# A change to a kernel

A Trainium2 kernel in raw Bass. Each change is traced through the code before it is run; then its result is given, and at the end why.

## The inputs

From the reference program:

~~~python
D_MODEL = 1024
BATCH = 1
SEQ = 512
DEPTH = 2
GRID_W = 64
CTX_LEN = 256
D_SSM = 512
D_FNET = 512
SSM_GROUP = 16
N_SSM_GROUPS = D_SSM // SSM_GROUP
STATE = 64
N_FNET_HEADS = 4
FNET_HEAD = D_FNET // N_FNET_HEADS
D_FF = 2816
N_MOD = 9
EPS = 1e-6
DT_MIN = 1e-3
DT_MAX = 1e-1
POS_BASE = 10000.0
kernel_name = "hybrid_s5_fnet_macaron_adaln_block"
_drawn_inputs = setup_inputs
def setup_inputs(seed: int = 0) -> dict:
    key = jax.random.key(seed)
    ks = jax.random.split(key, 24)
    f32 = jnp.float32
    D = D_MODEL
    G, P, H = N_SSM_GROUPS, STATE, SSM_GROUP
    nrm = lambda k, shape, s: jax.random.normal(k, shape, f32) * s
    n_idx = jnp.arange(P, dtype=f32)
    return {
        "x": nrm(ks[0], (BATCH, SEQ, D), 1.0),
        "c": nrm(ks[1], (BATCH, D), 1.0),
        "ctx": nrm(ks[2], (BATCH, CTX_LEN, D), 1.0),
        "c_ctx": nrm(ks[3], (D,), 1.0),
        "w_ada": nrm(ks[4], (DEPTH, D, N_MOD * D), 0.5 * D ** -0.5),
        "b_ada": nrm(ks[5], (DEPTH, N_MOD * D), 0.01),
        "norm_g": 1.0 + nrm(ks[6], (DEPTH, 6, D), 0.02),
        "ffn1_gu": nrm(ks[7], (DEPTH, D, 2 * D_FF), D ** -0.5),
        "ffn1_down": nrm(ks[8], (DEPTH, D_FF, D), D_FF ** -0.5),
        "ffn2_gu": nrm(ks[9], (DEPTH, D, 2 * D_FF), D ** -0.5),
        "ffn2_down": nrm(ks[10], (DEPTH, D_FF, D), D_FF ** -0.5),
        "w_in": nrm(ks[11], (DEPTH, D, D_SSM + D_FNET), D ** -0.5),
        "w_out": nrm(ks[12], (DEPTH, D_SSM + D_FNET, D), (D_SSM + D_FNET) ** -0.5),
        "ssm_lam_re": -0.5 + nrm(ks[13], (DEPTH, 2, G, P), 0.01),
        "ssm_lam_im": math.pi * n_idx + nrm(ks[14], (DEPTH, 2, G, P), 0.01),
        "ssm_log_dt": jax.random.uniform(ks[15], (DEPTH, 2, G), f32, math.log(DT_MIN), math.log(DT_MAX)),
        "ssm_b_re": nrm(ks[16], (DEPTH, 2, G, P, H), (2 * H) ** -0.5),
        "ssm_b_im": nrm(ks[17], (DEPTH, 2, G, P, H), (2 * H) ** -0.5),
        "ssm_c_re": nrm(ks[18], (DEPTH, 2, G, H, P), 2 ** -0.5),
        "ssm_c_im": nrm(ks[19], (DEPTH, 2, G, H, P), 2 ** -0.5),
        "ssm_d": nrm(ks[20], (DEPTH, D_SSM), 1.0),
        "w_glu": nrm(ks[21], (DEPTH, D_SSM, D_SSM), D_SSM ** -0.5),
        "w_fmix": nrm(ks[22], (DEPTH, N_FNET_HEADS, FNET_HEAD, FNET_HEAD), FNET_HEAD ** -0.5),
    }
def setup_inputs(seed=0):
    import zlib
    import numpy as np
    out = dict(_drawn_inputs(seed))
    spreads = {}
    factors = {'b_ada': 3.746, 'norm_g': 4.388, 'ssm_lam_re': 8.0}
    for name, (base, spread) in spreads.items():
        noise = np.random.default_rng([zlib.crc32(name.encode()), seed]).standard_normal(out[name].shape)
        drawn = base * np.exp(spread * noise) if base else spread * noise
        out[name] = __import__('jax').numpy.asarray(drawn.astype(out[name].dtype))
    for name, factor in factors.items():
        out[name] = (out[name] * factor).astype(out[name].dtype)
    return out
~~~

## The kernel

This version passes the check below. Parts that the changes do not touch are left out, as marked.

~~~python
import math
from contextlib import ExitStack
import numpy as np
import concourse.bass as bass
from concourse import mybir
DEPTH, D, SEQ, CTX = 2, 1024, 512, 256
TOK = SEQ + CTX
FF = 2816
KC = D // 128
FC = FF // 128
NMOD = 9
EPS = 1e-6
# ... lines 13 to 27 left out
RAW_SLOTS, SPLIT_SLOTS = 3, 3
# ... lines 29 to 40 left out
def build(nc, x, c, ctx_in, c_ctx, w_ada, b_ada, norm_g, ffn1_gu, ffn1_down, ffn2_gu, ffn2_down, w_in, w_out,
# ... lines 42 to 55 left out
    raw = sb("raw", [128, RAW_SLOTS, 1024], 72)
    wH = sb("wH", [128, SPLIT_SLOTS, 1024], 88, f32r)
    wL = sb("wL", [128, SPLIT_SLOTS, 1024], 100, f32r)
# ... lines 59 to 163 left out
    raw_ready = [sem(f"raw_ready{i}") for i in range(RAW_SLOTS)]
    w_hi = sem("w_hi")
    w_lo = sem("w_lo")
# ... lines 167 to 282 left out
    made = {"ffn": 0, "mix": 0, "post": 0, "pre": 0, "gen": 0, "spill": 0}
# ... lines 284 to 291 left out
    def make_ffn(tag, layer, gu, down, tok0, ride0, gen):
        nonlocal unit
        F = Section("ffn", FFN_COUNTS)
        F.tag, F.layer, F.tok0, F.ride0, F.base = tag, layer, tok0, ride0, unit
        unit += 6 * (FC // 2)
        F.late = [unit + 2]
# ... lines 298 to 307 left out
    def make_norm(layer, k, tok0, weight, S=None):
        N = Section("post", {})
        N.ctx_nth = N.nth
        N.has_next = True
        N.spill = S.spill if S else None
        N.layer, N.k, N.tok0, N.weight = layer, k, tok0, weight
        return N
    def make_pre(layer, k, tok0):
        N = Section("pre", {})
        N.ctx_nth = N.nth
        N.layer, N.k, N.tok0, N.sq = layer, k, tok0, sq
        N.banks = (6, 7)
        return N
    def make_mixer(tag, layer, gen):
# ... lines 322 to 325 left out
        M.late = [unit + 2]
# ... lines 327 to 330 left out
        M.tok0 = CTX if layer == DEPTH - 1 else 0
# ... lines 332 to 349 left out
    for p, pre, N in zip(plan, pres, [None] + [p[2] for p in plan]):
        p[1].pre = pre
        p[1].post = p[2]
        p[1].next = p[3]
        p[2].has_next = p[3] is not None
        pre.after = N
    NU = unit
# ... lines 357 to 369 left out
    def load_unit(sp, n, src):
        if n >= RAW_SLOTS:
            sp.wait_ge(w_lo, n - RAW_SLOTS + 1)
        dst = raw[:, n % RAW_SLOTS, :]
        if len(src.shape) == 3:
            dst = dst.rearrange("p (k c) -> p k c", k=src.shape[1])
        sp.dma_start(dst, src).then_inc(raw_ready[n % RAW_SLOTS], 16)
    def split_hi(act, n):
        if n >= NU:
            return
        act.wait_ge(raw_ready[n % RAW_SLOTS], 16 * (n // RAW_SLOTS + 1))
        if n >= SPLIT_SLOTS:
            act.wait_ge(w_used, n - SPLIT_SLOTS + 1)
        nc.scalar.activation(wH[:, n % SPLIT_SLOTS, :], raw[:, n % RAW_SLOTS, :], ACT.Copy).then_inc(w_hi, 1)
    def split_lo(dve, n):
        if n >= NU:
            return
        dve.wait_ge(w_hi, n + 1)
        nc.vector.tensor_tensor(wL[:, n % SPLIT_SLOTS, :], raw[:, n % RAW_SLOTS, :],
                                wH[:, n % SPLIT_SLOTS, :].bitcast(f32), ALU.subtract).then_inc(w_lo, 1)
# ... lines 390 to 396 left out
    def project(tok0, slot, wpairs, xh, xl, shift=0):
# ... lines 398 to 402 left out
    def wtile(n, cols=128):
        s = n % SPLIT_SLOTS
        return (wH[:, s, :].rearrange("p (k c) -> p k c", c=cols), wL[:, s, :].rearrange("p (k c) -> p k c", c=cols))
    def first_groups(pe, base, count, pre, between=None, cw_ready=None):
# ... lines 407 to 409 left out
        for k, u in order:
            if u == 0:
                pe.wait_ge(h_lo, KC * pre.nth + k + 1)
            if k == 0:
                pe.wait_ge(w_lo, base + u + 1)
# ... lines 415 to 467 left out
        before = STEPS * ((R - FIRST_RIDES) // 2)
# ... lines 469 to 583 left out
    def square_sums(pe, S, m, t0, t1, first=False, last=False):
        return row_sums(pe, 7, sq[:, m, :], t0, t1, first, last, statP[:, m, :])
    def last_chunks(pe, S, moving, first):
# ... lines 587 to 592 left out
        for m in range(first, KC - 2):
            pe.wait_ge(w_lo, S.wide + m // 2 + 1)
            last_wait(pe, S, m)
            signal(last_part(pe, S, m, moving, range(HC), (0, 1)), m)
            while S.next and m >= 2 and summed < m:
                pe.wait_ge(sq_y, KC * S.post.nth + summed + 1)
                square_sums(pe, S, summed, S.tok0, TOK, summed == 0)
                summed += 1
        pe.wait_ge(w_lo, S.wide + HC)
# ... lines 602 to 623 left out
    def ffn_tensor(pe, F, pre):
        def gate_up(i, g, ride):
# ... lines 626 to 630 left out
            pe.wait_ge(w_lo, n + 1)
            wh, wl = wtile(n)
            project(F.tok0, tile_slot(F, g), [(wh[:, k, :], wl[:, k, :]) for k in range(KC)], hH, hL).then_inc(w_used, 1)
        def down(i, g, p, between=None):
            n = F.base + i
            pe.wait_ge(w_lo, n + 2)
# ... lines 637 to 650 left out
        def last_down():
# ... lines 652 to 654 left out
            pe.wait_ge(w_lo, F.wide + 1)
# ... lines 656 to 769 left out
    def ffn_vector(dve, F):
        if F.ride0 == FIRST_RIDES + FFN_RIDES:
            make_fold(dve, F.ride0)
        def up(i, g, f):
# ... lines 774 to 780 left out
            split_lo(dve, F.base + i + 3)
            dve.wait_ge(mid_hi, F.n0["mid_hi"] + f + 1)
            nc.vector.tensor_tensor(midL[:, f % 4, F.tok0:TOK], midF[:, f % 2, F.tok0:TOK],
                                    midH[:, f % 4, F.tok0:TOK].bitcast(f32), ALU.subtract).then_inc(mid_lo, 1)
        def down(i, g, p, ride=None, following=None):
# ... lines 786 to 801 left out
            split_lo(dve, F.base + i + 3)
            split_lo(dve, F.base + i + 4)
        for j in range(2):
            if F.ride0 is not None and F.gen:
                ada_steps(dve, F.ride0, j * KC, (j + 1) * KC)
            split_lo(dve, F.base + 2 * j + 3)
# ... lines 808 to 810 left out
        for s in range(NPH - 1):
# ... lines 812 to 814 left out
            for j in range(2):
# ... lines 816 to 820 left out
                split_lo(dve, F.base + i + 3)
# ... lines 822 to 829 left out
    def last_adds(dve, S, ride=None):
        coef_post(dve, S.post)
        if S.next:
            coef_pre(dve, S.next)
            wait_back(dve, S.post)
# ... lines 835 to 838 left out
        for m in range(KC if S.tok0 else KC - 2):
# ... lines 840 to 856 left out
            if m % 2 and m < KC - 1:
                split_lo(dve, S.wide + 3 + m // 2)
        if S.tok0 == 0:
            for m in (KC - 2, KC - 1):
                add_first_half(dve, S, m, last_slot(S, m))
                dve.wait_ge(half_read, 2 * S.post.nth + m - (KC - 2) + 1)
# ... lines 863 to 870 left out
    def add_first_half(dve, S, m, slot):
        dve.wait_ge(half_ps, 2 * S.post.nth + m - (KC - 2) + 1)
# ... lines 873 to 960 left out
    def gen_pool(pool, F):
        l, S = F.layer, F.gen
# ... lines 963 to 974 left out
        for a, b, o, op in ((0, 1, BbR, ALU.subtract), (1, 0, BbI, ALU.add)):
# ... lines 976 to 996 left out
        def state_in(i):
# ... lines 998 to 1002 left out
            spread(gV, (BbR, BbI), k0, k1, d * NPAIR + q * QP, (ALU.subtract, ALU.add), v_made)
        def state_out(i):
# ... lines 1005 to 1017 left out
            spread(gW, (CTr, CTi), k0, k1, d * NPAIR + q * QP, (ALU.add, ALU.subtract), w_made)
# ... lines 1019 to 1025 left out
            at = strip[:, :, 112:128]
            plink(pool, tt(at, at, dterm[:], ALU.add))
            for p in range(QP):
                pool.dma_start(strip_d[l, q].rearrange("h (g w) -> h g w", g=QG)[:, 2 * p:2 * p + 2, :],
                               strip[32 * p:32 * p + GH]).then_inc(strip_store, 16)
        def phases(i):
            q, d = divmod(i, 2)
            if i == 0:
                pool.wait_ge(ada_turned, FIRST_RIDES)
            if i:
                pool.wait_ge(e_store, S.n0["e_store"] + 16 * i)
            plink(pool, nc.gpsimd.memset(EG[:, 0, :, 0:1], 1.0))
            plink(pool, nc.gpsimd.memset(EG[:, 1, :, 0:1], 0.0))
            t0 = d * NPAIR + q * QP
            for j in range(NPIV):
                n = 1 << j
                w = min(n, NCH - n)
                er, ei = EG[:, 0, :, 0:w], EG[:, 1, :, 0:w]
                pr, pi = (x[:, t0:t0 + QP].unsqueeze(2).broadcast_to([128, QP, w]) for x in level(j))
                a, b = et[:, 0, :, 0:w], et[:, 1, :, 0:w]
                plink(pool, tt(a, er, pr, ALU.mult))
                plink(pool, tt(b, ei, pi, ALU.mult))
                plink(pool, tt(EG[:, 0, :, n:n + w], a, b, ALU.subtract))
                plink(pool, tt(a, er, pi, ALU.mult))
                plink(pool, tt(b, ei, pr, ALU.mult))
                plink(pool, tt(EG[:, 1, :, n:n + w], a, b, ALU.add))
            pool.dma_start(piece_of(E_d, l, i, NCH), EG[:]).then_inc(e_store, 16)
        def pivots():
            for j in range(NPIV - 1):
                (a, b), (na, nb) = level(j), level(j + 1)
                plink(pool, tt(pt[:, 0], a, a, ALU.mult))
                plink(pool, tt(pt[:, 1], b, b, ALU.mult))
                plink(pool, tt(pt[:, 2], pt[:, 0], pt[:, 1], ALU.subtract))
                plink(pool, tt(pt[:, 0], a, b, ALU.mult))
                plink(pool, tt(pt[:, 3], pt[:, 0], pt[:, 0], ALU.add))
                plink(pool, tt(pt[:, 0], pt[:, 2], pt[:, 2], ALU.mult))
                plink(pool, tt(pt[:, 1], pt[:, 3], pt[:, 3], ALU.mult))
                plink(pool, tt(pt[:, 0], pt[:, 0], pt[:, 1], ALU.add))
                plink(pool, nc.gpsimd.tensor_scalar(pt[:, 0], pt[:, 0], -0.5, 1.5, ALU.mult, ALU.add))
                plink(pool, tt(na, pt[:, 2], pt[:, 0], ALU.mult))
                plink(pool, tt(nb, pt[:, 3], pt[:, 0], ALU.mult))
        for i in range(PIECES):
            state_in(i)
            if i and i % 2 == 0:
                skip_lag(i // 2 - 1)
            state_out(i)
            if i == 0:
                pivots()
            phases(i)
        skip_lag(HC - 1)
        pool.wait_ge(vt_store, S.n0["vt_store"] + 16 * PIECES)
        pool.wait_ge(w_store, S.n0["w_store"] + 16 * PIECES)
        pool.wait_ge(strip_store, S.n0["strip_store"] + 16 * QP * HC)
        reload_x(pool)
    def y_ready(eng, S, m):
        eng.wait_ge(S.read, S.read0 + m + 1)
    def add_squares(pool, N, S):
        if S.next:
            return
        for m in range(1, KC - 2):
            pool.wait_ge(sq_y, KC * N.nth + m + 1)
            ins = nc.gpsimd.tensor_tensor(sumY[:, N.tok0:TOK], (sq[:, 0] if m == 1 else sumY)[:, N.tok0:TOK],
                                          sq[:, m, N.tok0:TOK], ALU.add)
            if m < KC - 3:
                plink(pool, ins)
        ins.then_inc(sum_y, 1)
    LAST_POOL = KC // 2
    def wait_x(eng, N, m):
        if not N.has_next and m >= LAST_POOL:
            eng.wait_ge(x_last, m - LAST_POOL + 1)
        elif N.has_next and m:
            eng.wait_ge(x_added[m - 1], 16 * (N.nth + 1))
        else:
            eng.wait_ge(x_new, N.nth + m + 1)
    def wait_all_x(eng, N):
        for m in range(KC):
            wait_x(eng, N, m)
    def add_to_x(eng, engine, N, m, done):
        engine.tensor_tensor(xT[:, m, N.tok0:TOK], xT[:, m, N.tok0:TOK], yT[:, m, N.tok0:TOK], ALU.add)\
            .then_inc(done, 1)
# ... lines 1106 to 1112 stand in the diff
                pool.wait_ge(y_norm, KC * N.nth + m + 1)
                add_to_x(pool, nc.gpsimd, N, m, x_new)
            return
        for m in range(1, KC):
            pool.wait_ge(y_norm, KC * N.nth + m + 1)
            pool.dma_start(xT[:, m, N.tok0:TOK], yT[:, m, N.tok0:TOK], accum_op=ALU.add).then_inc(x_added[m - 1], 16)
    def row_sums(pe, bank, squares, t0, t1, first, last, weights=None):
        blocks = squares.rearrange("p (b q i) -> p q b i", q=4, i=32)
        b0, b1 = t0 // 128, t1 // 128
        for q in range(4):
            ins = nc.tensor.matmul(ps[32 * q:32 * q + 32, bank, 32 * b0:32 * b1],
                                   ones[:, 0:1].broadcast_to([128, 32]) if weights is None else weights,
                                   blocks[:, q, b0:b1, :], start=first, stop=last)
        return ins
    def columns(dve, bank, tok0, dst):
        b = tok0 // 128
        return nc.vector.tensor_reduce(dst[:, b:6], ps[:, bank, 32 * b:192].rearrange("p (b i) -> p b i", i=32),
                                       mybir.AxisListType.X, ALU.max, apply_transpose=True)
    def spread_matmuls(pe, bank_ctx, bank_lat, tok0, columns, done, done_ctx):
        for b in range(tok0 // 128, TOK // 128):
            bank, col = (bank_ctx, b * 128) if b < 2 else (bank_lat, b * 128 - CTX)
            ins = nc.tensor.matmul(ps[:, bank, col:col + 128], columns[:, b:b + 1].broadcast_to([128, 128]), ident[:],
                                   start=True, stop=True)
            if b == 1:
                ins.then_inc(done_ctx, 1)
        ins.then_inc(done, 1)
    def keep_clock(pe, count):
        for _ in range(count):
            nc.tensor.matmul(ps[:, 1, 0:128], ident[:], ident[:], start=True, stop=True)
    def end_sums(pe, N, S):
        bank = 2 * last_slot(S, 5)
        pe.wait_ge(sq_y, KC * N.nth + 6)
        pe.wait_ge(sum_y, 1)
        row_sums(pe, bank, sumY[:], N.tok0, TOK, True, False)
        for m in (KC - 2, KC - 1):
            pe.wait_ge(sq_y, KC * N.nth + m + 1)
            ins = row_sums(pe, bank, sq[:, m, :], N.tok0, TOK, False, m == KC - 1)
        ins.then_inc(ss_y, 1)
        keep_clock(pe, 3)
        pe.wait_ge(rs_y, N.nth + 1)
        spread_matmuls(pe, 2, 3, N.tok0, rstd, bc_y, bc_y_ctx)
        keep_clock(pe, 10)
        wait_x(pe, N, 0)
        keep_clock(pe, 3)
    def post_tensor(pe, N, S):
        if S.next is None:
            end_sums(pe, N, S)
            return
        nxt = S.next
        pe.wait_ge(sq_y, KC * N.nth + KC - 2)
        square_sums(pe, S, KC - 3, N.tok0, TOK)
        if N.tok0 == 0:
            for m in (KC - 2, KC - 1):
                pe.wait_ge(sq_half, 2 * N.nth + m - (KC - 2) + 1)
                square_sums(pe, S, m, 0, HALF)
        for m in (KC - 2, KC - 1):
            pe.wait_ge(sq_y, KC * N.nth + m + 1)
            ins = square_sums(pe, S, m, N.tok0 or HALF, TOK, False, m == KC - 1)
        ins.then_inc(ss_y, 1)
        for m in (0, KC - 2, KC - 1):
            ins = cross_sums(pe, S, m)
        ins.then_inc(ss_x, 1)
        pe.wait_ge(rs_y, N.nth + 1)
        spread_matmuls(pe, 4, 5, N.tok0, rstd, bc_y, bc_y_ctx)
        keep_clock(pe, 2)
        pre_spread(pe, nxt)
        if S.tag.startswith("f1"):
            head_weights(pe, S.gen)
        keep_clock(pe, 3)
        pe.wait_ge(h_tmp, KC * nxt.nth + 1)
        keep_clock(pe, 2)
        pe.wait_ge(h_hi, KC * nxt.nth + 1)
        keep_clock(pe, 2)
    def pre_tensor(pe, N):
        for m in range(KC):
            pe.wait_ge(sq_x, KC * N.nth + m + 1)
            ins = row_sums(pe, N.banks[0], N.sq[:, m, :], N.tok0, TOK, m == 0, m == KC - 1)
        ins.then_inc(ss_x, 1)
    def pre_spread(pe, N):
        pe.wait_ge(rs_x, N.nth + 1)
# ... lines 1193 to 1214 left out
    def cross_count(S, m):
        return (KC - CROSS_SUMMED + 1) * S.post.nth + max(0, m - CROSS_SUMMED + 1) + 1
# ... lines 1217 to 1230 left out
    def post_scalar(act, N, S):
        root(act, rstd[:], turnedY[:, :, 0] if S.next else rstd[:], N.tok0, cols_y, N.nth + 1, sd_y)
        for n in S.late:
# ... lines 1234 to 1244 left out
    def add_shift(act, N, first=0, last=KC):
# ... lines 1246 to 1271 left out
    def coef_pre(dve, N, first=0, last=KC):
# ... lines 1273 to 1297 left out
        dsync(dve)
        dlink(dve, nc.vector.tensor_tensor(x, x, d, ALU.add))
        dve.wait_ge(ss_x, N.nth + 2)
        columns(dve, 6, N.tok0, cross).then_inc(cols_x, 1)
        dve.wait_ge(cols_x, N.nth + 2)
        dsync(dve)
        dlink(dve, nc.vector.scalar_tensor_tensor(d, c, 2.0, r, ALU.mult, ALU.mult))
        dsync(dve)
        dlink(dve, nc.vector.tensor_tensor(x, x, d, ALU.add))
        dsync(dve)
        nc.vector.tensor_scalar(x, x, 0.0, None, ALU.max).then_inc(sum_x, 1)
    def post_vector(dve, N, S):
        dve.wait_ge(ss_y, N.nth + 1)
        b = N.tok0 // 128
        if S.next:
            nc.vector.transpose(turnedY[:, b:6].rearrange("p b i -> p (b i)"), ps[:, 7, 32 * b:192]).then_inc(cols_y, 1)
        else:
            columns(dve, 2 * last_slot(S, 5), N.tok0, rstd).then_inc(cols_y, 1)
        dve.wait_ge(sd_y, N.nth + 1)
        nc.vector.reciprocal(rstd[:, b:6], rstd[:, b:6]).then_inc(rs_y, 1)
        if S.next:
            new_sums(dve, N, S)
        else:
            wait_back(dve, N)
            dve.wait_ge(bc_y, N.nth + 1)
            dsync(dve)
            for m in range(KC):
                scale_y(dve, N, m)
            for m in range(LAST_POOL, KC):
                dve.wait_ge(y_norm, KC * N.nth + m + 1)
                add_to_x(dve, nc.vector, N, m, x_last)
    def flip_rows(dve, N):
        dve.wait_ge(ss_x, N.nth + 1)
        columns(dve, N.banks[0], N.tok0, sumX).then_inc(cols_x, 1)
    def inverse_x(dve, N):
        dve.wait_ge(sd_x, N.nth + 1)
        b = N.tok0 // 128
        nc.vector.reciprocal(rstdX[:, b:6], rstdX[:, b:6]).then_inc(rs_x, 1)
    LATE_COEFS = {4: (5, 7), 7: (6, 8)}
    def scaled(N, m, t0, t1, v):
        return nc.vector.scalar_tensor_tensor(tmpN[:, m % 2, t0:t1], xT[:, m, t0:t1], coefA[:, m, v:v + 1],
                                              seg_ps(*N.banks, v), ALU.mult, ALU.mult)
    def low(m, t0, t1, v):
        return nc.vector.scalar_tensor_tensor(hL[:, m, t0:t1], tmpN[:, m % 2, t0:t1], coefS[:, m, v:v + 1],
                                              hH[:, m, t0:t1].bitcast(f32), ALU.add, ALU.subtract)
    def rest(dve, N, m):
        dve.wait_ge(h_hi, KC * N.nth + m + 1)
        for t0, t1, v in token_segments(N.tok0):
            ins = low(m, t0, t1, v)
        ins.then_inc(h_lo, 1)
    def first_vector(dve, N):
        dve.wait_ge(bc_x_ctx, N.nth + 1)
        dsync(dve)
        c, l = token_segments(0)
        scaled(N, 0, *c).then_inc(h_tmp_ctx, 1)
        dve.wait_ge(bc_x, N.nth + 1)
        scaled(N, 0, *l).then_inc(h_tmp, 1)
        dve.wait_ge(h_hi_ctx, N.nth + 1)
        low(0, *c)
        scaled(N, 1, *c)
        dve.wait_ge(h_hi, KC * N.nth + 1)
        low(0, *l).then_inc(h_lo, 1)
        scaled(N, 1, *l).then_inc(h_tmp, 1)
        for m in range(2, KC):
            if m in LATE_COEFS:
                dve.wait_ge(ada_taken, LATE_COEFS[m][0])
                coef_pre(dve, N, m, LATE_COEFS[m][1])
                dsync(dve)
            dve.wait_ge(h_lo, KC * N.nth + m - 1)
            for t0, t1, v in token_segments(0):
                ins = scaled(N, m, t0, t1, v)
            ins.then_inc(h_tmp, 1)
            rest(dve, N, m - 1)
        rest(dve, N, KC - 1)
    def joined_chunk(dve, post, N, m, ahead):
        dve.wait_ge(h_lo, KC * N.nth + m - 1 if m >= 2 else KC * N.nth + 1)
        wait_x(dve, post, m)
        for t0, t1, v in token_segments(N.tok0):
            ins = scaled(N, m, t0, t1, v)
        ins.then_inc(h_tmp, 1)
# ... lines 1378 to 1384 stand in the diff
        dlink(dve, scale_part(post, 0, *c, seg_ps(4, 5, CTXV)))
        inverse_x(dve, N)
        dve.wait_ge(bc_y, post.nth + 1)
        scale_part(post, 0, *l, seg_ps(4, 5, LAT)).then_inc(y_norm, 1)
        dsync(dve)
        dlink(dve, add_part(*c[:2]))
        dve.wait_ge(y_norm, KC * post.nth + 1)
        add_part(*l[:2]).then_inc(x_new, 1)
        dve.wait_ge(bc_x_ctx, N.nth + 1)
        dsync(dve)
        scaled(N, 0, *c).then_inc(h_tmp_ctx, 1)
        dve.wait_ge(row_y, post.nth + 1)
        scale_y(dve, post, 1)
        dve.wait_ge(bc_x, N.nth + 1)
        wait_x(dve, post, 0)
        scaled(N, 0, *l).then_inc(h_tmp, 1)
        scale_y(dve, post, 2)
        dve.wait_ge(h_hi_ctx, N.nth + 1)
# ... lines 1403 to 1413 stand in the diff
        dsync(dve)
        scale_part(post, 0, *l, seg_ps(4, 5, LAT)).then_inc(y_norm, 1)
        dve.wait_ge(y_norm, KC * post.nth + 1)
        add_part(*l[:2]).then_inc(x_new, 1)
        dve.wait_ge(row_y, post.nth + 1)
        scale_y(dve, post, 1)
        dve.wait_ge(bc_x, N.nth + 1)
        wait_x(dve, post, 0)
        scaled(N, 0, *l).then_inc(h_tmp, 1)
# ... lines 1423 to 1430 stand in the diff
        return t[layer, q].rearrange("p (a t c) -> p a t c", a=2, t=QT, c=n)
    OUT_SLOTS = (0, 1, 2, 3)
    CTXR, LAT0, LATR = CTX // 2, CTX + 1, CTX + 1 + SEQ // 2
    MID_CTX, MID_LAT = CTX, TOK + 1
    def load_waits(sp, S):
        sp.wait_ge(vt_store, S.n0["vt_store"] + 16 * PIECES)
        sp.wait_ge(w_store, S.n0["w_store"] + 16 * PIECES)
        sp.wait_ge(strip_store, S.n0["strip_store"] + 16 * QP * HC)
    def mix_sync(sp, M, pre):
        l = M.layer
        wi = w_in[l].rearrange("(k p) n -> p k n", p=128)
        wg = w_glu[l].rearrange("(k p) n -> p k n", p=128)
        wo = w_out[l].rearrange("(k p) n -> p k n", p=128)
        wide = [slice(j * 256, (j + 1) * 256) for j in range(4)]
        units = [wi[:, :, m * 128:(m + 1) * 128] for m in range(8)]
        units += [wo[:, HC:, wide[j]] for j in range(3)] + [wg[:, :, wide[j]] for j in range(2)] + [wo[:, HC:, wide[3]]]
        units += [wo[:, 0:HC, wide[j]] for j in range(4)]
        def load_units(first, last):
            for i in range(first, last):
                load_unit(sp, M.base + i, units[i])
        def load_states(q):
            sp.dma_start(VTs[q % 2][:], quarter_scratch(VT_d, l, q, 128)).then_inc(set_v[q % 2], 16)
        def load_phases(q):
            sp.dma_start(Es[q % 2][:], quarter_scratch(E_d, l, q, NCH)).then_inc(set_e[q % 2], 16)
        def load_chunks(q):
            uv = u_d[l, q].rearrange("(g h) (t c) -> t h g c", g=QG, t=T8)
            sp.wait_ge(u_store[q % 2], M.n0[f"u_store{q % 2}"] + 16 * (q // 2 + 1))
            for t in range(T8):
                sp.dma_start(UC[q][t * GH:(t + 1) * GH, :, :], uv[t]).then_inc(set_u[q], 16)
        def load_outputs(q):
            sp.dma_start(Ws[q][:], quarter_scratch(W_d, l, q, 128)).then_inc(set_c[q], 16)
            sv = strip_d[l, q].rearrange("h (g w) -> h g w", w=STRIP)
            for t in range(T8):
                sp.dma_start(Tz[q][t * GH:(t + 1) * GH, :, :], sv[:, :, (T8 - 1 - t) * GH:(T8 - 1 - t) * GH + 128])\
                    .then_inc(set_c[q], 16)
        def load_y(q):
            sp.wait_ge(y_store[q % 2], M.n0[f"y_store{q % 2}"] + 16 * (q // 2 + 1))
            T = TOK - M.tok0
            yv = y_d[l, q].rearrange("(t h) (g c) -> g h t c", t=T8, g=QG)
            for g in range(QG):
                sp.dma_start(G[g * GH:(g + 1) * GH, q, 0:T].rearrange("h (t c) -> h t c", t=T8),
                             yv[g][:, :, M.c0:NCH]).then_inc(y_back[q], 16)
        load_units(0, RAW_SLOTS)
        load_waits(sp, M.gen)
        sp.wait_ge(w_used, M.base)
        load_units(RAW_SLOTS, 5)
        sp.wait_ge(h_lo, KC * pre.nth + 5)
        load_states(0)
        load_states(1)
        load_phases(0)
        sp.wait_ge(h_lo, KC * pre.nth + KC)
        load_phases(1)
        load_units(5, 7)
        load_chunks(0)
        load_chunks(1)
        sp.wait_ge(b_ps, M.n0["b_ps"] + 1)
        load_states(2)
        load_chunks(2)
        load_units(7, 8)
        load_chunks(3)
        sp.wait_ge(b_ps, M.n0["b_ps"] + 2)
        load_states(3)
        sp.wait_ge(states, M.n0["states"] + 1)
        sp.wait_ge(states_im, M.n0["states_im"] + 1)
        load_phases(2)
        sp.wait_ge(w_used, M.base + 8)
        sp.dma_start(seqCS[:], dft_lat[:, :, 0:2, :].rearrange("a p j t -> p a j t")).then_inc(dft, 16)
        sp.dma_start(ctxCS[:], dft_ctx[:, :, 0, :]).then_inc(dft, 16)
        load_outputs(0)
        sp.wait_ge(states, M.n0["states"] + 2)
        sp.wait_ge(states_im, M.n0["states_im"] + 2)
        load_phases(3)
        for q in range(1, HC - 1):
            load_outputs(q)
        sp.wait_ge(y_ps, M.n0["y_ps"] + 1)
        load_units(8, 11)
        sp.wait_ge(states, M.n0["states"] + HC)
        sp.wait_ge(states_im, M.n0["states_im"] + HC)
        load_outputs(HC - 1)
        for q in range(HC - 1):
# ... lines 1511 to 1553 left out
    def mix_tensor(pe, M, pre):
        l, tok0, c0 = M.layer, M.tok0, M.c0
        first_groups(pe, M.base, 3, pre, None, M.gen.n0["cw"] + 1)
        def proj(m):
            pe.wait_ge(proj_read, M.n0["proj_read"] + m - 1)
            pe.wait_ge(w_lo, M.base + m + 1)
# ... lines 1560 to 1659 left out
        def fourier_half(m):
# ... lines 1661 to 1668 left out
            pe.wait_ge(w_lo, M.base + n + 1)
# ... lines 1670 to 1674 left out
        def gate(m):
# ... lines 1676 to 1679 left out
            pe.wait_ge(w_lo, M.base + n + 1)
# ... lines 1681 to 1693 left out
        pe.wait_ge(w_lo, M.wide + 1)
# ... lines 1695 to 1728 left out
        l, tok0, c0 = M.layer, M.tok0, M.c0
# ... lines 1730 to 1884 left out
    def mix_vector(dve, M, pre):
        l, tok0, c0 = M.layer, M.tok0, M.c0
# ... lines 1887 to 1889 left out
        for i in range(RAW_SLOTS, 7):
            split_lo(dve, M.base + i)
# ... lines 1892 to 1899 left out
        def turn(q):
# ... lines 1901 to 1913 left out
            tt(zc[:], zc[:], zr, ALU.subtract).then_inc(turned, 1)
# ... lines 1915 to 1928 left out
        def turn_back(q):
# ... lines 1930 to 1935 left out
            for d, j0, j1, cols in segs:
                ts = slice(d * QP, (d + 1) * QP)
                ins = tt(SR[q][:, ts, cols], za[:, ts, j0:j1], zc[:, ts, j0:j1], ALU.subtract)
# ... lines 1939 to 1942 left out
        def fourier_rest(n):
            dve.wait_ge(f_hi, M.n0["f_hi"] + n + 1)
            for t0, t1, v in token_segments(tok0):
                for odd in range(2):
                    at = slice(t0 + odd, t1, 2)
                    ins = nc.vector.scalar_tensor_tensor(hL[:, HC + n, at], token_ps(M, n, v)[:, odd::2],
                                                         pm[:, v, odd, n:n + 1], hH[:, HC + n, at].bitcast(f32), ALU.add,
                                                         ALU.subtract)
            ins.then_inc(f_lo, 1)
        for q in range(HC):
            turn(q)
            if q == 0:
                split_lo(dve, M.base + 7)
# ... lines 1956 to 1962 left out
        for i in range(8, 11):
            split_lo(dve, M.base + i)
        fourier_rest(HC - 1)
        def rest_g(m):
            dve.wait_ge(g_hi, M.n0["g_hi"] + m + 1)
            tt(hL[:, m, tok0:TOK], G[:, m, 0:T], hH[:, m, tok0:TOK].bitcast(f32), ALU.subtract).then_inc(g_lo, 1)
# ... lines 1969 to 1971 left out
        def cat_rest(m):
            dve.wait_ge(cat_hi, M.n0["cat_hi"] + m + 1)
            tt(by_chunk(hL, m, tok0), zt[:, m, 0:T].rearrange("p (t c) -> p t c", t=T8),
               by_chunk(hH, m, tok0).bitcast(f32), ALU.subtract).then_inc(cat_lo, 1)
        rest_g(0)
        rest_g(1)
        split_lo(dve, M.base + 11)
        rest_g(2)
        split_lo(dve, M.base + 12)
        rest_g(3)
        split_lo(dve, M.base + 13)
        times_gate(0)
        times_gate(1)
        split_lo(dve, M.base + 14)
        times_gate(2)
        times_gate(3)
        split_lo(dve, M.base + 15)
        for m in range(HC):
            cat_rest(m)
        split_lo(dve, M.base + 16)
# ... lines 1992 to 2106 left out
    def start_vector(dve):
# ... lines 2108 to 2131 left out
        d(ts_(lt[:, 1, :], lt[:, 1, :], MAGIC, None, ALU.subtract))
# ... lines 2133 to 2147 left out
        def product(o_r, o_i, ar, ai, br, bi):
# ... lines 2149 to 2152 left out
            dlink(dve, tt(o_r, t0, t1, ALU.subtract))
# ... lines 2154 to 2161 left out
        for n in range(2):
            split_lo(dve, n)
# ... lines 2164 to 2167 left out
        split_lo(dve, 2)
# ... lines 2169 to 2174 left out
        d(nc.vector.reciprocal(lt[:, 11, :], t0))
        dlink(dve, ts_(lt[:, 12, :], li, -1.0, None, ALU.mult))
        dsync(dve)
        product(lt[:, 13, :], lt[:, 14, :], lt[:, 10, :], LkI[:, 1, :], lr, lt[:, 12, :])
        dlink(dve, tt(cfR[:], lt[:, 13, :], lt[:, 11, :], ALU.mult))
        dlink(dve, tt(cfI[:], lt[:, 14, :], lt[:, 11, :], ALU.mult))
        product(lt[:, 13, :], lt[:, 14, :], cs, sn, cs, sn)
        product(lt[:, 15, :], lt[:, 16, :], lt[:, 13, :], lt[:, 14, :], lt[:, 13, :], lt[:, 14, :])
        product(lt[:, 13, :], lt[:, 14, :], lt[:, 15, :], lt[:, 16, :], lt[:, 15, :], lt[:, 16, :])
        dlink(dve, tt(t0, lt[:, 13, :], lt[:, 13, :], ALU.mult))
        d(tt(t1, lt[:, 14, :], lt[:, 14, :], ALU.mult))
        d(tt(t0, t0, t1, ALU.add))
        d(ts_(t0, t0, -0.5, 1.5, ALU.mult, ALU.add))
        dlink(dve, tt(P8R[:], lt[:, 13, :], t0, ALU.mult))
        tt(P8I[:], lt[:, 14, :], t0, ALU.mult).then_inc(s_pow, 1)
    def end_tensor(pe, N):
        wait_all_x(pe, N)
        for b in range(4):
            if b >= 2:
                pe.wait_ge(s_ocp, b - 1)
            for m in range(KC):
                bank = 4 + 2 * (b % 2) + m // 4
                ins = nc.tensor.transpose(ps[:, bank, (m % 4) * 128:(m % 4) * 128 + 128],
                                          xT[:, m, CTX + b * 128:CTX + (b + 1) * 128], ident[:])
            ins.then_inc(s_ops, 1)
    def end_scalar(act, N):
        for b in range(4):
            act.wait_ge(s_ops, b + 1)
            bank = 4 + 2 * (b % 2)
            nc.scalar.activation(ostage[:, b, :], ps[:, bank:bank + 2, :].rearrange("p b c -> p (b c)"), ACT.Copy)\
                .then_inc(s_ocp, 1)
    def end_sync(sp):
        for b in range(4):
            sp.wait_ge(s_ocp, b + 1)
            sp.dma_start(out[0, b * 128:(b + 1) * 128, :], ostage[:, b, :]).then_inc(s_out, 16)
        sp.wait_ge(s_out, 64)
    with stack:
        block = stack.enter_context(nc.Block())
        @block.sync
        def _(sp):
            start_sync(sp)
            for (kind, S, _, _), pre in zip(plan, pres):
                (ffn_sync if kind == "ffn" else lambda e, s: mix_sync(e, s, pre))(sp, S)
            end_sync(sp)
        @block.gpsimd
        def _(pool):
            start_pool(pool)
            for (kind, S, N, nxt), pre in zip(plan, pres):
                if kind == "mix":
                    mix_pool(pool, S, pre)
                elif S.gen:
                    gen_pool(pool, S)
                add_squares(pool, N, S)
                post_pool(pool, N, S)
        @block.tensor
        def _(pe):
            start_tensor(pe)
            for (kind, S, N, nxt), pre in zip(plan, pres):
                (ffn_tensor if kind == "ffn" else mix_tensor)(pe, S, pre)
                post_tensor(pe, N, S)
            end_tensor(pe, plan[-1][2])
        @block.scalar
        def _(act):
            start_scalar(act)
            for kind, S, N, nxt in plan:
                (ffn_scalar if kind == "ffn" else mix_scalar)(act, S, N)
                post_scalar(act, N, S)
                if nxt:
                    add_shift(act, nxt, 0, 1)
                    if S.tag.startswith("f1"):
                        take_head_weights(act, S.gen)
                    add_shift(act, nxt, 1, KC)
            end_scalar(act, plan[-1][2])
        @block.vector
        def _(dve):
            start_vector(dve)
            for (kind, S, N, nxt), pre in zip(plan, pres):
                if kind == "ffn":
                    ffn_vector(dve, S)
                else:
# ... lines 2255 to 2261 stand in the diff
def shape_tables():
    quarter = D // 4
    omega = (np.float32(1.0) / (np.float32(10000.0) ** (np.arange(quarter, dtype=np.float32) / np.float32(quarter))))
    omega = omega.astype(np.float32)
    def code(n):
        ang = (np.arange(n, dtype=np.float32)[:, None] * omega[None, :]).astype(np.float32)
        enc = np.concatenate([np.sin(ang), np.cos(ang)], axis=-1).astype(np.float32)
        return np.ascontiguousarray(enc.T.reshape(4, 128, n).transpose(1, 0, 2))
    def dft(n):
        a = np.outer(np.arange(n), np.arange(n)) % n * (2 * np.pi / n)
        return np.cos(a) / np.sqrt(n), np.sin(a) / np.sqrt(n)
    def rows(m):
        n = m.shape[0]
        return m.reshape(n // 128, 128, n).transpose(1, 0, 2)
    cl, sl = dft(SEQ)
    cc, sc = dft(CTX)
    ch, sh = dft(128)
    lat = np.stack([rows(cl), rows(-sl)])
    cx = np.stack([rows(cc), rows(-sc)], axis=1)
    hd = np.stack([ch, sh], axis=1)
    return {"pos_row": code(SEQ // GRID_W), "pos_col": code(GRID_W), "dft_lat": lat, "dft_ctx": cx, "dft_head": hd}
def kernel(**inputs):
    import concourse.bacc as bacc
    from concourse.bass_utils import run_bass_kernel_spmd
    nc = bacc.Bacc("TRN2", target_bir_lowering=False, num_devices=1)
    arrays, args = {}, []
    tables = {k: np.ascontiguousarray(v, dtype=np.float32) for k, v in shape_tables().items()}
    for name in _INS + list(tables):
        a = np.ascontiguousarray(inputs[name]) if name in _INS else tables[name]
        arrays[f"in_{name}_dram"] = a
        args.append(nc.dram_tensor(f"in_{name}_dram", a.shape, mybir.dt.from_np(a.dtype), kind="ExternalInput").ap())
    args.append(nc.dram_tensor("out_0_dram", (1, SEQ, D), f32, kind="ExternalOutput").ap())
    build(nc, *args)
    r = run_bass_kernel_spmd(nc, [arrays], core_ids=[0])
    return r.results[0]["out_0_dram"]
~~~

## The check

Each version is built for the chip and then run in the instruction-level simulator with its race detector on. The run must end, and the outputs must be finite and agree with the reference within bounds. A version can fail by a data race, a semaphore race, a deadlock, NaN or inf, wrong values, a read of memory that it has not written, or a refusal by the build. The simulator fills memory that was never written with NaN and refuses most reads of bytes that still belong to an earlier tile. The race detector takes semaphore waits and drains, with what follows from them, as order. Queue order serves between TensorE's matmuls and transposes, except in the row-tile case below; on another engine it does not order a compute instruction's write after an earlier compute instruction's read, whatever the distance. It also counts as data races, when nothing orders them, two engines on one PSUM bank and 32-partition quadrant, reads included; two matmuls from different row tiles of one tiling mode into one bank and quadrant; and two Pool instructions in which different Q7 cores both read or both write the same 16 partitions, the cores being counted from each operand's start partition. A wait on an engine's compute instruction covers its earlier compute instructions. Most reads of SBUF or PSUM bytes last written under another tensor's name are refused, padding included.

## Change 1, to the kernel above

~~~diff
--- before.py
+++ after.py
@@ -1106,7 +1106,15 @@
     def wait_back(eng, N):
         if N.spill:
             eng.wait_ge(x_back, 16 * N.spill)
+    def late_lo(pool, n):
+        if n >= NU:
+            return
+        pool.wait_ge(w_hi, n + 1)
+        nc.gpsimd.tensor_tensor(wL[:, n % SPLIT_SLOTS, :], raw[:, n % RAW_SLOTS, :],
+                                wH[:, n % SPLIT_SLOTS, :].bitcast(f32), ALU.subtract).then_inc(w_lo, 1)
     def post_pool(pool, N, S):
+        for n in S.late:
+            late_lo(pool, n)
         wait_back(pool, N)
         if not N.has_next:
             for m in range(LAST_POOL):
@@ -1378,7 +1386,7 @@
         if m + ahead < KC:
             scale_y(dve, post, m + ahead)
         rest(dve, N, m)
-    def joined_vector(dve, post, N, late):
+    def joined_vector(dve, post, N):
         c, l = token_segments(0)
         dve.wait_ge(bc_y_ctx, post.ctx_nth + 1)
         dsync(dve)
@@ -1403,11 +1411,9 @@
         low(0, *c)
         dve.wait_ge(h_hi, KC * N.nth + 1)
         low(0, *l).then_inc(h_lo, 1)
-        for n in late:
-            split_lo(dve, n)
         for m in range(1, KC):
             joined_chunk(dve, post, N, m, 2)
-    def joined_vector_latent(dve, post, N, late):
+    def joined_vector_latent(dve, post, N):
         l = token_segments(N.tok0)[0]
         inverse_x(dve, N)
         dve.wait_ge(bc_y, post.nth + 1)
@@ -1423,8 +1429,6 @@
         scale_y(dve, post, 2)
         rest(dve, N, 0)
         scale_y(dve, post, 3)
-        for n in late:
-            split_lo(dve, n)
         for m in range(1, KC):
             joined_chunk(dve, post, N, m, 3)
     def quarter_scratch(t, layer, q, n):
@@ -2255,7 +2259,7 @@
                     mix_vector(dve, S, pre)
                 post_vector(dve, N, S)
                 if nxt:
-                    (joined_vector_latent if nxt.tok0 else joined_vector)(dve, N, nxt, S.late)
+                    (joined_vector_latent if nxt.tok0 else joined_vector)(dve, N, nxt)
 _INS = ['x', 'c', 'ctx', 'c_ctx', 'w_ada', 'b_ada', 'norm_g', 'ffn1_gu', 'ffn1_down', 'ffn2_gu', 'ffn2_down',
         'w_in', 'w_out', 'ssm_lam_re', 'ssm_lam_im', 'ssm_log_dt', 'ssm_b_re', 'ssm_b_im', 'ssm_c_re', 'ssm_c_im',
         'ssm_d', 'w_glu', 'w_fmix']
~~~

### Trace

**Step 1. Hunks in order.**
- 1106: adds `late_lo(pool, n)`, a Pool `tensor_tensor` reading `raw[n%3]` and `wH[n%3]`, writing `wL[n%3]`, waiting on `w_hi`, incrementing `w_lo`. `post_pool` calls it for `S.late` before `wait_back`.
- 1378: `joined_vector` loses its `late` argument.
- 1403: `joined_vector` loses its `split_lo(dve, n)` loop; `joined_vector_latent` loses the argument.
- 1423: `joined_vector_latent` loses its loop.
- 2255: the call drops `S.late`.

**Step 2. Which unit moves, and is each unit still split once?** `F.late = [unit + 2]` and `M.late = [unit + 2]` are set after `unit` advanced (the FFN line is printed), so late is the third unit of the next section. A mixer has 8+3+2+1+4 = 18 units with the wide ones at 14 to 17. `mix_vector` ends with `split_lo(dve, M.base + 16)`. `last_adds` then does `S.wide + 3 + m // 2` for m = 1, 3, 5, which is base+17, +18, +19. The late unit is base+20, and the next section begins at its own base+3: `range(RAW_SLOTS, 7)` in a mixer, `F.base + 2 * j + 3` in an FFN. Call the late unit n. DVE makes n-2 and n-1, Pool makes n, DVE makes n+1. Counts stay whole. In the last section n >= NU, so `late_lo` returns.

**Step 3. Operands.** All three are SBUF tiles of [128, 1024] starting at partition 0, so Pool never meets PSUM, which the Trainium skill's GPSIMD page forbids it. Subtract is an ordinary elementwise operation that page places on the cores. The output is `f32r`, as on Vector; whether the builder treats a Pool producer of f32r differently is not stated by the Trainium skill. No printed line shows a refusal.

**Step 4. Data order into the Pool instruction.** `pool.wait_ge(w_hi, n + 1)` covers the ACT write of `wH[n%3]`. ACT itself waited `raw_ready`, so the load of raw is ordered too. The old reader of `wL[n%3]` is TensorE on unit n-3; `split_hi` waits `w_used >= n - 2`, which is that unit's use, so the write is ordered after the read through ACT. The DVE write of that slot came before TensorE's use. No open path here.

**Step 5. Data order out of it.** The load of n+3 into the same raw slot waits `w_lo >= n + 1`. `split_hi(n+3)` waits that load and `w_used >= n + 1`, and TensorE uses unit n behind a `w_lo >= n + 1` wait. `split_lo(n+3)` follows by `w_hi`. These all hold provided that value n+1 of `w_lo` cannot be reached without Pool's increment. That is the next question.

**Step 6. Two engines now increment `w_lo`: can Pool go before DVE's n-1?** The load of n only needs `w_lo >= n - 2`, and `w_used >= n - 2` does not by itself need DVE's split of n-1. However, `post_scalar` begins with `root(act, ..., cols_y, N.nth + 1, sd_y)` and only then reaches `for n in S.late:`. `cols_y` is incremented by DVE in `post_vector`, after `last_adds`, where unit n-1 was split at m = 5. A wait on that later DVE instruction covers the earlier split. With ACT's split of n after it, `w_hi >= n + 1` on Pool stands behind DVE's increment n. The bodies of `root` and of the loop are left out; the printed arguments give this order.

**Step 7. Can DVE's n+1 go before Pool's n?** This matters: DVE no longer issues both. `split_lo(n+1)` waits `w_hi >= n + 2`; ACT's `split_hi(n+1)` waits `w_used >= n - 1`, meaning TensorE finished unit n-2, the section's first. For a mixer, `first_groups(pe, M.base, 3, ...)` handles three units, with `if k == 0: pe.wait_ge(w_lo, base + u + 1)`. Its `if u == 0` wait on each h chunk points to k outside and u inside: (0,0), (0,1), (0,2), (1,0) and so on. The wait at (0,2) is `w_lo >= base + 3`, which is n+1, and unit 0 finishes only at (7,0). So the chain is Pool's increment, TensorE's wait, `w_used`, ACT, `w_hi`, DVE n+1. It is not circular, since DVE n+1 cannot supply the count that TensorE is waiting for.

**Step 8. The same for an FFN.** The `first_groups` call and the list `order` are left out. With count 3 the chain is that of step 7. With count 2 it would be missing, and the remaining path would be `x_added`: Pool's accumulating DMAs come after `late_lo` on its queue, and DVE waits for them in `joined_chunk` before `split_lo(base+3)`. A DMA's completion need not prove an earlier Pool compute instruction finished, so that path alone would be weak. Splitting exactly three units before each section, with three slots, fits count 3, but the lines are unseen.

**Step 9. Could Pool's new wait lock the machine?** Pool now stops at `w_hi >= n + 1` before issuing the DMAs that signal `x_added`. ACT needs `cols_y`, the load, and `w_used >= n - 2`. `cols_y` needs DVE's `ss_y`, from TensorE, none of it behind this post's accumulates. When the next section is a mixer, SP issues `load_units(0, RAW_SLOTS)` before any other wait of that section; `n` waits for `w_lo >= n - 2`, a DVE increment. In the removed DVE place the same `w_hi` wait stood before `joined_chunk(1)`, that is before the first wait on `x_added[0]` in `joined_chunk`, so on the DVE side late already had to be ready without that accumulate. When the section has a generator, `reload_x` is queued ahead of `post_pool`, so `x_back`, which DVE's `last_adds` waits for, is already under way. `add_squares` runs only without a next section. No cycle found.

**Step 10. Waits lost with the removed loops.** After removal, `low(0, *l).then_inc(h_lo, 1)` is followed by `joined_chunk(1)`, which waits `h_lo >= KC * N.nth + 1` and `wait_x`. The lost `w_hi` wait guarded only the removed splits' own accesses to `wH`, raw and `wL`. `scaled(N, 1, ...)` writes `tmpN[:, 1]`; the earlier norm's ACT reads of it were waited for there through `h_hi`. The bank reads stay behind `bc_x`. In the latent form `rest(dve, N, 0)` still waits `h_hi` and `scale_y(dve, post, 3)` precedes the loop unchanged.

**Step 11. Neighbours on Pool.** After `late_lo` come `wait_back` and DMAs on `xT` and `yT`, not `wL`. Before it are generator or mixer instructions on other tensors; the successive `late_lo` of one section is single. Its operands and any full-height neighbour start at partition 0, so the core split agrees.

**Step 12. Weighing.** The riskiest new access is the shared `w_lo`: closed below by `cols_y` in front of ACT's late split, and above by `pe.wait_ge(w_lo, base + u + 1)` at u = 2 before the first unit is released. The FFN's call is unseen, which leaves a semaphore race as the chief alternative. The forecast is a pass.

Verdict before the run: it passes the check (chance of passing: 73 in 100).

### Result

The version passed the check. It also gave the right result on a Trainium2 chip.

## Why change 1 passed

A near version deadlocked:

~~~text
DeadlockException: Deadlock detected!
simulate(): machine quiescent with 26 timeline(s) still parked — deadlock:
  core 0 I-1070: parked on SemWait { wait: SyncWait { sync_type: semaphore, id: 252, ant_name: Some("s_ocp"), wait_mode: sem_ge_imm, wait_value: Some(1), wait_reg: None }, receive_overhead_ns: 0 }
  core 0 I-19731: parked on SemWait { wait: SyncWait { sync_type: semaphore, id: 145, ant_name: Some("x_new"), wait_mode: sem_ge_imm, wait_value: Some(6), wait_reg: None }, receive_overhead_ns: 29 }
[cut]
~~~

From that version to this one:

~~~diff
--- before.py
+++ after.py
@@ -1108,4 +1108,6 @@
             eng.wait_ge(x_back, 16 * N.spill)
     def late_lo(pool, n):
+        if n >= NU:
+            return
         pool.wait_ge(w_hi, n + 1)
         nc.gpsimd.tensor_tensor(wL[:, n % SPLIT_SLOTS, :], raw[:, n % RAW_SLOTS, :],
~~~

The easiest break is at the end of the plan. `F.late = [unit + 2]` and `M.late = [unit + 2]` always name the next section's third unit, but the last section has no next one, and `NU = unit`. Its late number is therefore NU + 2.

`split_hi` returns for n >= NU, so `w_hi` never passes NU, while `pool.wait_ge(w_hi, n + 1)` would ask for NU + 3. The guard `if n >= NU: return` in `late_lo` keeps Pool from that wait. The old code needed no such guard: it called the DVE loop only under `if nxt:`, and `split_lo` has its own. `post_pool` runs in every section.

The near version lacks exactly those two lines. Pool then stops before the loop in which `add_to_x(pool, nc.gpsimd, N, m, x_new)` signals. The message shows a wait on `x_new` for 6, which is `x_new, N.nth + m + 1` with m = 0 and likely nth = 5, and the output side parked on `s_ocp` for 1. The printed part does not show Pool's own wait. The rule comes from the code: a wait must not ask for more increments than are made.

Elsewhere `w_lo` stays in unit order: ACT's late split likely follows DVE's via `cols_y`, and TensorE's `w_lo` waits likely precede DVE's next split.

The trace in hindsight. Step 2 decided the case: the last section has n >= NU and `late_lo` returns, which is the line the near version lacks. Step 12 named the shared `w_lo` as the riskiest place instead, a different risk that its lines answer only in part.

Step 6 rested on the left-out body of `root` and loop in `post_scalar`. Step 7 rested on an inferred `order` and step 8 on an unseen `first_groups` call for the FFN. The pass settles, for the checker, the doubt about an f32r result from Pool, the FFN's `w_lo` order and the cycle of step 9. The correct chip run shows that this build ran there; it does not prove the ordering for every schedule.

To carry over. When work moves from a place called only if there is a next section to one called in every section, run the last section by hand and check that each wait's value can still be reached.
